# A change to a kernel

A Trainium2 kernel in Tile. Each change is traced through the code before it is run; then its result is given, and at the end why.

## The inputs

From the reference program:

~~~python
D_MODEL = 1024
BATCH = 1
SEQ = 1024
DEPTH = 1
HEAD_DIM = 64
GRID_W = 64
NA_HEADS = 8
NA_KH = 8
NA_KW = 16
DIL_CONFIGS = ((128, 1), (512, 4), (2048, 16))
DIL_HEADS_PER_GROUP = 4
DIL_HEADS = DIL_HEADS_PER_GROUP * len(DIL_CONFIGS)
DIL_QBLOCK = 64
ROT_DIM = HEAD_DIM // 4
ROPE_THETA = 500000.0
D_FF = -(-8 * D_MODEL // (3 * 256)) * 256
EPS = 1e-6
NEG_INF = -1e30
WA = NA_HEADS * HEAD_DIM
WB = DIL_HEADS * HEAD_DIM
WB_OUT = DIL_HEADS_PER_GROUP * HEAD_DIM
W_IN = 3 * WA + 3 * WB + 2 * D_MODEL
kernel_name = "hybrid_natten_dilated_gated_encoder"
f32 = jnp.float32
_drawn_inputs = setup_inputs
def setup_inputs(seed: int = 0) -> dict:
    key = jax.random.key(seed)
    ks = jax.random.split(key, 20)
    nrm = lambda k, shape, scale: jax.random.normal(k, shape, f32) * scale
    d = D_MODEL
    return {
        "x": nrm(ks[0], (BATCH, SEQ, d), 1.0),
        "c": nrm(ks[1], (BATCH, d), 1.0),
        "w_ada": nrm(ks[2], (DEPTH, d, 6 * d), 0.5 * d ** -0.5),
        "b_ada": nrm(ks[3], (DEPTH, 6 * d), 0.02),
        "g_norm1": 1.0 + nrm(ks[4], (DEPTH, d), 0.05),
        "g_norm2": 1.0 + nrm(ks[5], (DEPTH, d), 0.05),
        "w_in": nrm(ks[6], (DEPTH, d, W_IN), d ** -0.5),
        "b_gate": nrm(ks[7], (DEPTH, 2 * d), 0.02),
        "g_qa": 1.0 + nrm(ks[8], (DEPTH, HEAD_DIM), 0.05),
        "g_ka": 1.0 + nrm(ks[9], (DEPTH, HEAD_DIM), 0.05),
        "g_qb": 1.0 + nrm(ks[10], (DEPTH, HEAD_DIM), 0.05),
        "g_kb": 1.0 + nrm(ks[11], (DEPTH, HEAD_DIM), 0.05),
        "rpb": nrm(ks[12], (DEPTH, NA_HEADS, 2 * NA_KH - 1, 2 * NA_KW - 1), 0.1),
        "w_proj_a": nrm(ks[13], (DEPTH, WA, d), WA ** -0.5),
        "w_proj_b": nrm(ks[14], (DEPTH, WB_OUT, d), WB_OUT ** -0.5),
        "w_o": nrm(ks[15], (DEPTH, d, d), d ** -0.5),
        "w_ffn_in": nrm(ks[16], (DEPTH, d, 2 * D_FF), d ** -0.5),
        "w_ffn_out": nrm(ks[17], (DEPTH, D_FF, d), D_FF ** -0.5),
    }
def setup_inputs(seed=0):
    import zlib
    import numpy as np
    out = dict(_drawn_inputs(seed))
    spreads = {}
    factors = {'b_ada': 3.36,
     'g_norm1': 8.0,
     'g_norm2': 3.757,
     'b_gate': 8.0,
     'g_qa': 8.0,
     'g_ka': 8.0,
     'g_qb': 8.0,
     'g_kb': 8.0,
     'rpb': 8.0}
    for name, (base, spread) in spreads.items():
        noise = np.random.default_rng([zlib.crc32(name.encode()), seed]).standard_normal(out[name].shape)
        drawn = base * np.exp(spread * noise) if base else spread * noise
        out[name] = __import__('jax').numpy.asarray(drawn.astype(out[name].dtype))
    for name, factor in factors.items():
        out[name] = (out[name] * factor).astype(out[name].dtype)
    return out
~~~

## The kernel

This version passes the check below. Parts that the changes do not touch are left out, as marked.

~~~python
from contextlib import ExitStack
import numpy as np
import concourse.bass as bass
import concourse.tile as tile
from concourse import mybir
from concourse.masks import make_identity
from concourse._compat import with_exitstack
F32 = mybir.dt.float32
F32R = mybir.dt.float32r
AF = mybir.ActivationFunctionType
ALU = mybir.AluOpType
S = 1024
D = 1024
KT = 8
FF = 2816
FT = 22
HT = 11
EPS = 1e-6
NEG = -1e30
NRAW, NHL = 6, 10
NC, NE, HELD = 7, 13, 6
EARLY = tuple(i for k in range(5) for i in (k, k + HT))
LATE = (3, 4, 5, 6, 7)
MORD = (3, 4, 5, 6, 7, 2, 0, 1)
MSIG = {0: ((2, 0), (2, 1)), 1: ((0, 0), (0, 1)), 2: ((1, 0), (1, 1))}
MKEEP = {3: 3, 4: 4, 5: 5, 6: 6, 7: 7}
MSLOT = {4: 2, 5: 0, 6: 1}
NLAND = 22
W2C = {0: (0,), 1: (1,), 2: (2, 3), 3: (4,), 4: (5,), 5: (6, 7), 6: (8,), 7: (9,), 8: (10,)}
KFIRST, KLAST, OT = (3, 4, 2, 0, 5, 6, 1, 7), (2, 0, 1, 3, 4, 5, 6, 7), 3
PP, QT, AQ, AT, AV = 100, 0, 0, 0, 0
WARM = 40
XSQ = "avavaaaa"
XSC = "ddddvvvv"
XE = ("av", "vv", "aa", "aa", "vv", "aa", "va", "va")
@with_exitstack
def hybrid_layer(ctx: ExitStack, tc: tile.TileContext, x, colp, wada1, wada2, bada2, wqkv, wg, wpa, wpb,
                 wo, w1, w2, hgain, ropeg, rope, rbias, bmask, g2r, out):
    nc = tc.nc
    def pool(name, side, **kw):
        return tc.alloc_tile_pool(name=name, bufs=1, side=side, reuse_waits="tile", **kw)
    const = pool("const", "left")
    wp = pool("w", "left")
    ctx.enter_context(tc.manual_schedule(engines={mybir.EngineType.PE}))
    ps = tc.alloc_tile_pool(name="ps", bufs=2, space=bass.MemoryType.PSUM)
    mod_d = tc.dram_tile([4096], F32, name="mod_d")
    stat_d = tc.dram_tile([S, 24], F32, name="stat_d")
    u_d = tc.dram_tile([6, 128, S], F32, name="u_d")
    o_d = tc.dram_tile([6, 128, S], F32, name="o_d")
    v_d = tc.dram_tile([8, S, 128], F32, name="v_d")
    sig_d = tc.dram_tile([4, 2, 128, S], F32, name="sig_d")
    ga_d = tc.dram_tile([7, HT, 128, 512], F32, name="ga_d")
    w2_d = tc.dram_tile([4, HT, 128, 512], F32, name="w2_d")
    x2_d = tc.dram_tile([S, D], F32, name="x2_d")
    w1_d = tc.dram_tile([2, 4, 128, 512], F32, name="w1_d")
    e_d = tc.dram_tile([4, 2, 128, 512], F32, name="e_d")
    def bank(tag):
        return ps.tile([128, 512], F32, tag=tag, name="ps_" + tag)
    nc.scalar.preload_act_table_set("natural_log_exp_and_others")
    cp = const.tile([128, 72], F32, name="cp")
    nc.sync.dma_start(cp, colp)
    c_c, g1_c, g2_c = cp[:, 0:8], cp[:, 8:16], cp[:, 16:24]
    bsc1, bsh1 = cp[:, 24:32], cp[:, 32:40]
    bg_c = cp[:, 56:72]
    hg = const.tile([128, 4], F32, name="hg")
    nc.sync.dma_start(hg, hgain)
    ident = const.tile([128, 128], F32, name="ident")
    make_identity(nc, ident)
    ones = const.tile([128, 1], F32, name="ones")
    nc.vector.memset(ones, 1.0)
    eps = const.tile([128, 1], F32, name="eps")
    nc.vector.memset(eps, EPS)
    for i in (0, 2):
        nc.vector.scalar_tensor_tensor(hg[:, i:i + 1], hg[:, i:i + 1], 0.125, hg[:, i + 1:i + 2],
                                       op0=ALU.mult, op1=ALU.mult)
    cact = const.tile([128, 8], F32, name="cact")
    nc.scalar.activation(cact, c_c, AF.Exp, scale=-1.0)
    nc.vector.tensor_scalar(cact, cact, 1.0, None, op0=ALU.add)
    nc.vector.reciprocal(cact, cact)
    nc.vector.tensor_mul(cact, cact, c_c)
    bg1 = const.tile([128, 8], F32, name="bg1")
    nc.vector.scalar_tensor_tensor(bg1, bsc1, 1.0, g1_c, op0=ALU.add, op1=ALU.mult)
    def fview(ap):
        return ap.bitcast(F32)
    def wload(src, n):
        raw = wp.tile([128, 512], F32, tag="raw", bufs=NRAW, name="raw")
        nc.sync.dma_start(raw[:, :n], src)
        return raw[:, :n]
    def wsplit(r, eng=None):
        n = r.shape[1]
        hi = wp.tile([128, 512], F32R, tag="hi", bufs=NHL, name="whi")
        lo = wp.tile([128, 512], F32R, tag="lo", bufs=NHL, name="wlo")
        nc.scalar.activation(hi[:, :n], r, AF.Copy)
        (eng or nc.gpsimd).tensor_sub(lo[:, :n], r, fview(hi[:, :n]))
        return hi, lo
    def wslot(src, n):
        return wsplit(wload(src, n))
    def rstd(p, n, width, ss, tag):
        v = p.tile([128, width], F32, tag="rv", bufs=3, name="rv")
        y = p.tile([128, width], F32, tag="ry", bufs=3, name="ry")
        z = p.tile([128, width], F32, tag="rz", bufs=3, name="rz")
        nc.scalar.activation(y, ss, AF.Ln, scale=1.0 / n, bias=eps)
        nc.vector.tensor_scalar(v, ss, 1.0 / n, EPS, op0=ALU.mult, op1=ALU.add)
        nc.scalar.activation(y, y, AF.Exp, scale=-0.5)
        nc.vector.tensor_mul(z, y, v)
        nc.vector.scalar_tensor_tensor(z, z, -0.5, y, op0=ALU.mult, op1=ALU.mult)
        nc.vector.scalar_tensor_tensor(y, z, 1.5, y, op0=ALU.add, op1=ALU.mult)
        return y
    PASS = ((0, 0), (0, 1), (1, 0))
    h1p = pool("h1", "left")
    hT = [h1p.tile([128, KT, S], F32R, name="hT0")]
    xp_ = pool("xin", "left")
    ap_ = pool("attn", "right")
    wide = [128, S]
    c32 = ap_.tile([128, 256], F32, tag="sq", bufs=1, name="c32").rearrange("p (k n) -> p k n", k=8)
    nc.vector.memset(c32, 0.0)
    nc.vector.tensor_copy(c32[:, :, 0], cact)
    NBIG = 7
    def big(name, shape=None, dtype=F32):
        return ap_.tile(shape or wide, dtype, tag="big", bufs=NBIG, name=name)
    yT = [ap_.tile([128, 4, S], F32, tag="qk", bufs=2, name="yT") for _ in range(2)]
    land = [big("land") for _ in range(NBIG)]
    seq = [0]
    def landing():
        seq[0] += 1
        return land[(seq[0] - 1) % NBIG]
# ... lines 127 to 130 left out
    for t in range(8):
        xt = xp_.tile([128, S], F32, name=f"xt{t}")
        nc.sync.dma_start(xt, x[t * 128:(t + 1) * 128, :])
        xts.append(xt)
    wblk = {}
    def load_block(k):
        wblk[k] = [landing().rearrange("p (k n) -> p k n", k=4) for _ in range(2)]
        for hf in range(2):
            nc.sync.dma_start(wblk[k][hf], wada1[k, :, hf * 4:hf * 4 + 4, :])
    def unit_load(u, k):
        return wload(wqkv[u, :, k, :], 384)
    raw0 = []
    def start_load(k):
        if k < KT:
            load_block(k)
            raw0.append(unit_load(0, k))
    for k in range(3):
        start_load(k)
# ... lines 149 to 152 left out
    def x_squares(t):
        p, i = divmod(t, 2)
        if i == 0:
            ss2[p] = ap_.tile([128, 2], F32, tag="ss2", bufs=2, name="ss2")
        acc, junk = ss2[p][:, i:i + 1], hT[0][:, t, :]
        if XSQ[t] == "a":
            nc.scalar.activation(junk, xts[t], AF.Square, accum_out=acc)
        else:
            nc.vector.tensor_tensor_reduce(junk, xts[t], xts[t], 1.0, 0.0, ALU.mult, ALU.add, acc)
    def x_rstd(p):
        v, y, z = (ap_.tile([128, 2], F32, tag=f"xs{i}", bufs=2, name=f"xs{i}") for i in range(3))
        nc.scalar.activation(y, ss2[p], AF.Ln, scale=1.0 / D, bias=eps)
        nc.vector.tensor_scalar(v, ss2[p], 1.0 / D, EPS, op0=ALU.mult, op1=ALU.add)
        nc.scalar.activation(y, y, AF.Exp, scale=-0.5)
        nc.vector.tensor_mul(z, y, v)
        nc.vector.scalar_tensor_tensor(z, z, -0.5, y, op0=ALU.mult, op1=ALU.mult)
        nc.vector.scalar_tensor_tensor(y, z, 1.5, y, op0=ALU.add, op1=ALU.mult)
        xr[p] = y
    def x_scale(t):
        r = xr[t // 2][:, t % 2:t % 2 + 1]
        if XSC[t] == "d":
            xd[t] = ap_.tile([128, 128], F32, tag="stg", bufs=3, name="xd")
            nc.vector.tensor_scalar(xd[t], ident, r, None, op0=ALU.mult)
        else:
            nc.vector.tensor_scalar(xts[t], xts[t], r, None, op0=ALU.mult)
    def x_turn(t):
        for g in range(2):
            pt = xp[t, g] = bank("dvs"[t % 3])
            for i in range(4):
                src, dst = xts[t][:, (g * 4 + i) * 128:(g * 4 + i + 1) * 128], pt[:, i * 128:(i + 1) * 128]
                if XSC[t] == "d":
                    nc.tensor.matmul(dst, src, xd[t], start=True, stop=True)
                else:
                    nc.tensor.transpose(dst, src, ident)
    def x_evac(t, gs=(0, 1)):
        for g in gs:
            dst = yT[g][:, :, t * 128:(t + 1) * 128]
            src = xp[t, g].rearrange("p (k q) -> p k q", k=4)
            if XE[t][g] == "v":
                nc.vector.tensor_copy(dst, src)
            else:
                nc.scalar.activation(dst, src, AF.Copy)
    UNITS = [(0, 0), (0, 1), (1, 0), (1, 1), (2, 0), (2, 1), (3, 0), (3, 1), (3, 2), (3, 3)]
    def tok(part, k, t):
        return hT[part][:, k, t * 128:(t + 1) * 128]
    rtab = []
    def rope_tab():
        cs = ap_.tile([128, 4, 64], F32, tag="qn", bufs=5, name="cs").rearrange("p h (a b) -> p (h a) b", b=32)
        nc.sync.dma_start(cs, rope)
        tb = ap_.tile([128, 8, 2, 2, 16], F32, tag="rtab", bufs=1, name="rtab")
        for qk in range(2):
            for f in range(2):
                nc.gpsimd.tensor_tensor(tb[:, :, f, qk, :], cs[:, :, f * 16:f * 16 + 16],
                                        rg[:, qk, f, None, :].to_broadcast([128, 8, 16]), op=ALU.mult)
        return tb
    rg = const.tile([128, 2, 2, 16], F32, name="rg")
    nc.sync.dma_start(rg, ropeg)
    bm = ap_.tile([128, 512], F32, tag="bm", bufs=1, name="bmask")
# ... lines 211 to 213 left out
    def ada_row(c):
        pm = bank("t")
        nc.tensor.matmul(pm[0:1, :], ones, ada_acc[c], start=True, stop=True)
        row = wp.tile([1, 512], F32, tag="raw", bufs=NRAW, name="row")
        br = wp.tile([1, 512], F32, tag="raw", bufs=NRAW, name="brow")
        nc.sync.dma_start(br, bada2[:, c * 512:(c + 1) * 512])
        nc.vector.tensor_add(row, pm[0:1, :], br)
        nc.sync.dma_start(mod_d[c * 512:(c + 1) * 512].rearrange("(o n) -> o n", o=1), row)
    def ada_step():
# ... lines 223 to 233 left out
        if kk == 0:
            ada_acc[c] = ap_.tile([128, 512], F32, tag="acc2", bufs=1, name="acc2")
            nc.vector.tensor_scalar(ada_acc[c], wa, cact[:, 0:1], None, op0=ALU.mult)
        else:
            nc.vector.scalar_tensor_tensor(ada_acc[c], wa, cact[:, kk:kk + 1], ada_acc[c],
# ... lines 239 to 241 left out
    def proj_chunk(U, t, k):
        if k == 0:
            U.pd[t] = bank("d" if U.u else "t")
        pd = U.pd[t]
        for i, (a, b) in enumerate(PASS):
            nc.tensor.matmul(pd[:, :384], tok(a, k, t), U.w[k][b][:, :384],
                             start=(k == 0 and i == 0), stop=(k == KT - 1 and i == 2))
    def urgent(off):
        def deco(f):
            def g(*a):
                with tc.high_priority(off):
                    return f(*a)
            return g
        return deco
    @urgent(PP)
    def proj_post(U, t):
        pd = U.pd[t]
        qn = ap_.tile([128, 4, 64], F32, tag="qn", bufs=5, name="qn")
        U.qn[t] = qn
        pq = pd[:, :256].rearrange("p (h d) -> p h d", h=4)
        sq = ap_.tile([128, 256], F32, tag="sq", bufs=1, name="sq")
        nc.scalar.activation(sq, pd[:, :256], AF.Square)
        nc.scalar.activation(qn, pq, AF.Copy)
        ss = ap_.tile([128, 4], F32, tag="ss4", bufs=2, name="ss4")
        nc.vector.tensor_reduce(ss, sq.rearrange("p (h d) -> p h d", h=4), axis=mybir.AxisListType.X, op=ALU.add)
        r = rstd(ap_, 64, 4, ss, "q")
        nc.vector.tensor_tensor(qn, qn, r[:, :, None].to_broadcast([128, 4, 64]), op=ALU.mult)
        if U.kind < 3:
            ra = ap_.tile([128, 4, 16], F32, tag="ra", bufs=2, name="ra")
            rb = ap_.tile([128, 4, 16], F32, tag="rb", bufs=2, name="rb")
            tb = U.tab[:, t]
            v4 = lambda z: z.rearrange("p (a b) c -> p a b c", a=2)
            tv = lambda f, c0, c1: tb[:, f, :, None, c0:c1].to_broadcast([128, 2, 2, c1 - c0])
            nc.gpsimd.tensor_tensor(v4(ra), v4(qn[:, :, 0:16]), tv(0, 0, 16), op=ALU.mult)
            nc.gpsimd.tensor_tensor(v4(rb[:, :, 0:8]), v4(qn[:, :, 8:16]), tv(1, 0, 8), op=ALU.mult)
            nc.gpsimd.tensor_tensor(v4(rb[:, :, 8:16]), v4(qn[:, :, 0:8]), tv(1, 8, 16), op=ALU.mult)
            nc.gpsimd.tensor_tensor(qn[:, :, 0:16], ra, rb, op=ALU.add)
        if U.kind == 0:
            nc.scalar.activation(U.v[:, t, :], pd[:, 256:384], AF.Copy)
        else:
            vs = ap_.tile([128, 128], F32, tag="vs", bufs=2, name="vs")
            nc.scalar.activation(vs, pd[:, 256:384], AF.Copy)
            vd = v_d[U.u - 2]
            nc.sync.dma_start(vd[t * 128:(t + 1) * 128, :], vs)
            if t == 7 and U.kind == 1:
                vv = vd.rearrange("(h i r) d -> h i r d", h=2, r=4)
                uv = U.v.rearrange("p (r h) d -> p h r d", h=2)
                for j in range(2):
                    nc.sync.dma_start(uv[:, j], vv[j])
            elif t == 7 and U.kind == 2:
                nc.sync.dma_start(U.v, vd.rearrange("(i u) d -> i u d", u=8))
            elif t == 7:
                vv = vd.rearrange("(r j c) d -> j c r d", r=16, c=8)
                for j in range(8):
                    nc.sync.dma_start(U.v[:, j, :], vv[j])
    @urgent(QT)
    def qk_turn(U, t, tag="v"):
        qf = U.qn[t].rearrange("p h d -> p (h d)")
        pt = bank(tag)
        for i in range(2):
            nc.tensor.transpose(pt[:, i * 128:(i + 1) * 128], qf[:, i * 128:(i + 1) * 128], ident)
        g = hg[:, 0:1] if U.kind == 3 else hg[:, 2:3]
        ops = []
        for i in range(2):
            hi, lo = U.qk[2 * i], U.qk[2 * i + 1]
            src = pt[:, i * 128:(i + 1) * 128]
            if U.kind == 0:
                hi, lo = hi[:, t * 128:(t + 1) * 128], lo[:, t * 128:(t + 1) * 128]
            elif U.kind < 3:
                n = 4 * U.kind
                c = slice(t * 128 // n, (t + 1) * 128 // n)
                hi, lo = (z.rearrange("p (r i) -> p r i", r=n)[:, :, c] for z in (hi, lo))
                src = src.rearrange("p (i r) -> p r i", r=n)
            else:
                hi, lo = (z.rearrange("p (w r) -> p r w", r=16)[:, 2 * t:2 * t + 2] for z in (hi, lo))
                src = src.rearrange("p (r w) -> p r w", r=2)
            ops.append((hi, lo, src))
        (qh, ql, qs), (kh, kl, ks) = ops
        nc.scalar.activation(qh, qs, AF.Identity, scale=g)
        nc.scalar.activation(kh, ks, AF.Copy)
        nc.vector.scalar_tensor_tensor(ql, qs, g, fview(qh), op0=ALU.mult, op1=ALU.subtract)
        nc.vector.tensor_sub(kl, ks, fview(kh))
    def new_unit(u, w):
        U = Unit()
        U.kind, U.pair = UNITS[u]
        U.u = u
        U.w = w
        U.pd, U.qn = {}, {}
        qk = ap_.tile([128, 4, S], F32R, tag="qk", bufs=2, name="qk")
        U.qk = [qk[:, i, :] for i in range(4)]
        U.v = big("v", [128, 8, 128])
        if U.kind < 3:
            if not rtab:
                rtab.append(rope_tab())
            U.tab = rtab[0]
            U.st = ap_.tile([128, 9, 4], F32, tag="st", bufs=2, name="st")
        else:
            U.bias = []
            for h in range(2):
                b = big("rb", [128, 768])
                nc.sync.dma_start(b, rbias[U.pair * 2 + h])
                U.bias.append(b)
        return U
    class Item:
        pass
    def unit_items(U):
        o = u_d[U.kind * 2 + U.pair] if U.kind < 3 else o_d[U.pair]
        res = []
        def add(slot, item, q0, nq, kb0, nkb, masks, dst):
            I = Item()
            I.U, I.item, I.q0, I.nq, I.kb0, I.nkb, I.masks, I.dst = U, item, q0, nq, kb0, nkb, masks, dst
            I.P, I.PT, I.last = [None, None], [None, None], False
            res.append((slot, I))
        if U.kind == 0:
            for m in range(9):
                if m == 0:
                    mk = bm[:64, 128:256]
                    add(0, 0, 0, 64, 0, 1, (mk, mk), o[:, 0:64])
                elif m == 8:
                    mk = bm[:64, 64:192]
                    add(7, 8, 960, 64, 7, 1, (mk, mk), o[:, 960:1024])
                else:
                    mk = bm[:, 64:320]
                    add(m, m, 128 * m - 64, 128, m - 1, 2, (mk, mk), o[:, 128 * m - 64:128 * m + 64])
        elif U.kind == 1:
            for t in range(8):
                mk = bm[:, 128:384] if t % 2 == 0 else bm[:, 0:256]
                add(t, t, t * 128, 128, (t // 2) * 2, 2, (mk, mk), o[:, t * 128:(t + 1) * 128])
        elif U.kind == 2:
            for t in range(8):
                mk = bm2[:, :128]
                add(t, t, t * 128, 128, t, 1, (mk, mk), o[:, t * 128:(t + 1) * 128])
        else:
            for t in range(8):
                k0, k1 = max(t - 1, 0), min(t + 1, 7)
                c0 = 512 if t == 0 else (384 if t == 7 else 0)
                nk = (k1 - k0 + 1) * 128
                add(t, t, t * 128, 128, k0, k1 - k0 + 1, [b[:, c0:c0 + nk] for b in U.bias], o[:, t * 128:(t + 1) * 128])
        res[-1][1].last = True
        return res
    def at_scores(I):
        U, nq = I.U, I.nq
        nk = I.nkb * 128
        I.pS = [bank("s") for _ in range(2)]
        for i, (a, b) in enumerate(PASS):
            for h in range(2):
                hs = slice(h * 64, h * 64 + 64)
                nc.tensor.matmul(I.pS[h][:nq, :nk], U.qk[a][hs, I.q0:I.q0 + nq],
                                 U.qk[2 + b][hs, I.kb0 * 128:I.kb0 * 128 + nk], start=(i == 0), stop=(i == 2))
    @urgent(AQ)
    def at_qk(I, h):
        U, nq = I.U, I.nq
        nk = I.nkb * 128
        pS = I.pS[h]
        P = I.P[h] = ap_.tile([128, 384], F32, tag="p", bufs=4, name="P")
        if U.kind < 3:
            nm, sm = U.st[:nq, I.item, h:h + 1], U.st[:nq, I.item, 2 + h:3 + h]
        else:
            sx = ap_.tile([128, 3], F32, tag="sx", bufs=4, name="sx")
            nm, sm = sx[:nq, 0:1], sx[:nq, 1:2]
        nc.vector.tensor_tensor_reduce(P[:nq, :nk], pS[:nq, :nk], I.masks[h], -1.0, 3.0e38, ALU.add, ALU.min, nm)
        nc.scalar.activation(P[:nq, :nk], P[:nq, :nk], AF.Exp, scale=-1.0, bias=nm, accum_out=sm)
        if U.kind == 3:
            nc.vector.reciprocal(sx[:nq, 2:3], sm)
            nc.vector.tensor_scalar(P[:nq, :nk], P[:nq, :nk], sx[:nq, 2:3], None, op0=ALU.mult)
    @urgent(AT)
    def at_turn(I, h):
        nq, nkb = I.nq, I.nkb
        P = I.P[h]
        pt = bank("t")
        for i in range(nkb):
            nc.tensor.transpose(pt[:, i * 128:i * 128 + nq], P[:nq, i * 128:(i + 1) * 128], ident[:nq, :nq])
        PT = I.PT[h] = ap_.tile([128, 3, 128], F32, tag="pT", bufs=3, name="PT")
        src = pt.rearrange("p (b q) -> p b q", q=128)[:, :nkb, :nq]
        if h:
            nc.vector.tensor_copy(PT[:, :nkb, :nq], src)
        else:
            nc.scalar.activation(PT[:, :nkb, :nq], src, AF.Copy)
    @urgent(AV)
    def at_pv(I):
        U, nq, nkb = I.U, I.nq, I.nkb
# ... lines 423 to 428 left out
        st = ap_.tile([128, 128], F32, tag="stg", bufs=3, name="stg")
# ... lines 430 to 449 left out
    def combine_stats():
        sa = ap_.tile([128, 8, 3, 2, 4], F32, tag="sa", bufs=1, name="sa")
        nc.sync.dma_start(sa.rearrange("p t g a c -> p t (g a c)"), stat_d.rearrange("(t p) c -> p t c", p=128))
        nM = ap_.tile([128, 8, 2, 2], F32, tag="nM", bufs=1, name="nM")
        fe = ap_.tile([128, 3, 8, 2, 2], F32, tag="fe", bufs=1, name="fe")
        tw = ap_.tile([128, 8, 2, 2], F32, tag="tw", bufs=1, name="tw")
        tot = ap_.tile([128, 8, 2, 2], F32, tag="tot", bufs=1, name="tot")
# ... lines 457 to 471 left out
    def combine_prep(i):
# ... lines 473 to 475 left out
        ut = wp.tile([128, 512], F32, tag="raw", bufs=NRAW, name="ut")
# ... lines 477 to 488 left out
        fb = wp.tile([128, 4, 2, 64], F32, tag="raw", bufs=NRAW, name="fb")
        for hd in range(2):
            nc.vector.tensor_copy(fb[:, :, hd, :], cb["fe"][:, g, hf * 4:hf * 4 + 4, pr, hd, None]
                                  .to_broadcast([128, 4, 64]))
        cb[i] = (fb, ut, uv, cb["acc"])
# ... lines 494 to 501 left out
        def v(z):
            return z if g == 0 else z.rearrange("p (i r) -> p i r", r=n)
# ... lines 504 to 511 left out
    def mm_set(pb, wsl, src, ksrc, n, ntot, done, hs):
        for j in range(n):
            for i, (a, b) in enumerate(PASS):
                nc.tensor.matmul(pb, wsl[a][:, j * 128:(j + 1) * 128], src[b][:, ksrc + j, hs],
                                 start=(done == 0 and j == 0 and i == 0),
                                 stop=(done + j == ntot - 1 and i == 2))
    NPRE = 11
    def gate_w(i, br):
        if (i, br) not in gw:
            gw[i, br] = [wslot(wg[i, :, 8 * br + 4 * j:8 * br + 4 * j + 4, :], 512) for j in range(2)]
    def gate_pre(n):
# ... lines 523 to 525 left out
        def chunk(k):
            if k == 0:
                gate_w(i, br)
                st["p"] = bank("d")
            j, kk = divmod(k, 4)
            for q, (a, b) in enumerate(PASS):
                nc.tensor.matmul(st["p"], gw[i, br][j][a][:, kk * 128:(kk + 1) * 128], hT[b][:, k, hs],
                                 start=(k == 0 and q == 0), stop=(k == 7 and q == 2))
            if k == 7:
                if hf == 0:
                    gsig[i, br] = big("gsig")
                dst = gsig[i, br][:, hs]
                nc.scalar.activation(dst, st["p"], AF.Identity, bias=bg_c[:, 8 * br + i:8 * br + i + 1])
                nc.sync.dma_start(sig_d[i, br][:, hs], dst)
        return [lambda k=k: chunk(k) for k in range(8)]
    gw, gsig = {}, {}
    units = []
    ready = {}
    extra = {}
    w0 = []
    U = new_unit(0, w0)
    units.append(U)
    rowk = {}
    def ada_rows(k):
        if k >= KT:
            return
        pa = bank("t")
        for kk in range(8):
            j = 32 * (kk % 4)
            nc.tensor.matmul(pa[j:j + 32, :256], c32[:, kk, :], wblk[k][kk // 4][:, kk % 4, :],
                             start=(kk < 4), stop=(kk >= 4))
        start_load(k + 3)
        def copy():
            rowk[k] = ap_.tile([128, 384], F32, tag="p", bufs=4, name="rowk")[:, :256]
            nc.scalar.activation(rowk[k], pa[:, :256], AF.Copy)
        rowk[k] = copy
    sck = {}
    def ada_turn(k):
        ps_m = sck[k] = bank("t")
        for i in range(2):
            nc.tensor.matmul(ps_m[:, i:i + 1], rowk[k][:, i * 128:i * 128 + 128], ones, start=True, stop=True)
    def ada_cols(k):
        ps_m = sck[k]
        sc = sck[k] = ap_.tile([128, 2], F32, tag="sc", bufs=3, name="sc")
        nc.vector.scalar_tensor_tensor(sc[:, 0:1], ps_m[:, 0:1], g1_c[:, k:k + 1], bg1[:, k:k + 1],
                                       op0=ALU.mult, op1=ALU.add)
        nc.vector.tensor_add(sc[:, 1:2], ps_m[:, 1:2], bsh1[:, k:k + 1])
    def h_half(k, hf):
        sc = sck[k]
        hs = slice(hf * 512, hf * 512 + 512)
        y = yT[k // 4][:, k % 4, hs]
        nc.vector.tensor_scalar(y, y, sc[:, 0:1], sc[:, 1:2], op0=ALU.mult, op1=ALU.add)
        nc.scalar.activation(hT[0][:, k, hs], y, AF.Copy)
        if hf == 0:
            w0.append(wsplit(raw0[k]))
        nc.vector.tensor_sub(hT[1][:, k, hs], y, fview(hT[0][:, k, hs]))
    def start_chunk(k, ts):
        for t in ts:
            for i, (a, b) in enumerate(PASS):
                nc.tensor.matmul(U.pd[t][:, :384], tok(a, k, t), U.w[k][b][:, :384],
                                 start=(k == 0 and i == 0), stop=(k == KT - 1 and i == 2))
    x_squares(0)
    x_squares(1)
    x_rstd(0)
    x_scale(0)
    x_scale(1)
    x_turn(0)
    x_turn(1)
    x_squares(2)
    x_squares(3)
    x_evac(0, (0,))
    x_rstd(1)
    x_scale(2)
    x_scale(3)
    x_turn(2)
    x_turn(3)
    x_squares(4)
    x_squares(5)
    x_evac(0, (1,))
    x_evac(1, (0,))
    x_rstd(2)
    x_scale(4)
    x_scale(5)
    x_turn(4)
    x_evac(1, (1,))
    x_squares(6)
    x_squares(7)
    x_rstd(3)
    x_scale(6)
    x_scale(7)
    x_evac(2)
    x_evac(3)
    x_turn(5)
    ada_rows(0)
    rowk[0]()
    x_turn(6)
    ada_turn(0)
    ada_rows(1)
    x_evac(4)
    x_turn(7)
    ada_cols(0)
    xp_.release()
    h1l = pool("h1l", "left")
    hT.append(h1l.tile([128, KT, S], F32R, name="hT1"))
    x_evac(5)
    h_half(0, 0)
    rowk[1]()
    x_evac(6)
    x_evac(7)
    ada_turn(1)
    ada_rows(2)
    h_half(0, 1)
    rowk[2]()
    ada_cols(1)
    h_half(1, 0)
    h_half(1, 1)
    for tg, t in zip(["d", "d", "s", "s", "v", "v"], range(6)):
        U.pd[t] = bank(tg)
    for k in range(KT):
        start_chunk(k, (0, 1, 2))
        if k + 2 < KT:
            ada_turn(k + 2)
            ada_cols(k + 2)
            h_half(k + 2, 0)
            h_half(k + 2, 1)
        start_chunk(k, (3, 4, 5))
        if k + 3 < KT:
            ada_rows(k + 3)
            rowk[k + 3]()
    region.close()
    for t in range(6):
        proj_post(U, t)
    cur, prev, done = [], [], []
    raws = {}
    nextw = {}
    for n in range(6, 92):
        u, t = divmod(n, 8)
        if u < 10:
            if t == 0:
                units.append(new_unit(u, [nextw[u, k] for k in range(KT)]))
            U = units[u]
            chunks = [lambda k=k, U=U, t=t: proj_chunk(U, t, k) for k in range(KT)]
        elif n - 80 < NPRE:
            chunks = gate_pre(n - 80)
        else:
            chunks = []
        if u + 1 < 10:
            for k in ([0, 1, 2, 3, 4, 5, 6, 7] if n == 6 else [t] if u else []):
                raws[u + 1, k] = unit_load(u + 1, k)
            if t == 6:
                for k in range(2):
                    nextw[u + 1, k] = wsplit(raws[u + 1, k])
        if t == 2 and 1 <= u <= 10:
            for slot, I in unit_items(units[u - 1]):
                ready.setdefault(8 * u + 2 + slot, []).append(I)
        if n == 8 * 7 + 5:
            combine_stats()
        ci = n - (8 * 7 + 7)
        if 0 <= ci < 12:
            combine_prep(ci)
        done, prev, cur = prev, cur, ready.pop(n, [])
        def chunk():
            if chunks:
                chunks.pop(0)()
                k = 8 - len(chunks)
                if t == 7 and u + 1 < 10 and k < 8 and k >= 2:
                    nextw[u + 1, k] = wsplit(raws[u + 1, k], nc.vector if k % 2 else None)
        turns = [(units[0], tt) for tt in {8: (0, 1, 2), 9: (3, 4), 10: (5,), 11: (6,), 12: (7,)}.get(n, ())]
        if 10 <= n <= 81:
            turns.append((units[(n - 2) // 8], (n - 2) % 8))
        chunk()
        chunk()
        chunk()
        chunk()
        if n < 10:
            while chunks:
                chunk()
        for I in cur:
            at_scores(I)
            at_qk(I, 0)
            at_qk(I, 1)
        for I in done:
            at_pv(I)
        for q in turns:
            qk_turn(*q, "s" if n < 10 else "v")
        for I in prev:
            at_turn(I, 0)
            at_turn(I, 1)
        chunk()
        chunk()
        chunk()
        chunk()
        if n >= 8 and (t != 7 or u > 8) and ada_state["i"] < 65:
            ada_step()
        if 1 <= ci < 13:
            combine_step(ci - 1)
        while chunks:
            chunk()
        if u < 10:
            proj_post(U, t)
    for br in range(2):
        gate_w(3, br)
    ap_.release()
    sgp = pool("sig", "right")
    sig = {}
    def sig_tile(i, br):
        z = sgp.tile(wide, F32, tag="sg", bufs=10, name="sg")
        for hf in range(2):
            sig.setdefault((i, br, hf), z[:, hf * 512:hf * 512 + 512])
    for i in LATE:
        for br in range(2):
            sig_tile(i, br)
    sig[2, 1, 1] = sgp.tile([128, 512], F32, name="s2")
    lnd = pool("land", "right")
    def gates(i, br):
        gate_w(i, br)
        for hf in range(2):
            hs = slice(hf * 512, hf * 512 + 512)
            if i * 4 + br * 2 + hf < NPRE:
                continue
            pb = bank("ds"[br])
            for j in range(2):
                mm_set(pb, gw[i, br][j], hT, 4 * j, 4, 8, 4 * j, hs)
            nc.scalar.activation(sig[i, br, hf], pb, AF.Sigmoid, bias=bg_c[:, 8 * br + i:8 * br + i + 1])
    def sig_load(i, br, hf):
        if i * 4 + br * 2 + hf < NPRE:
            hs = slice(hf * 512, hf * 512 + 512)
            nc.sync.dma_start(sig[i, br, hf], sig_d[i, br][:, hs])
            nc.scalar.activation(sig[i, br, hf], sig[i, br, hf], AF.Sigmoid)
    mw = {}
    def merge_w(i):
        if i not in mw:
            mw[i] = wslot(wpa[i], 512), wslot(wpb[i], 256)
    def merge(i):
        merge_w(i)
        wa, wb = mw[i]
        for hf in range(2):
            hs = slice(hf * 512, hf * 512 + 512)
            ppa, ppb = bank("tv"[hf]), bank("ds"[hf])
            mm_set(ppa, wa, oT, 0, 4, 4, 0, hs)
            mm_set(ppb, wb, oT, 4, 2, 2, 0, hs)
# ... lines 767 to 772 left out
    def o_split():
        for pr in (4, 5, 0, 1, 2, 3):
            for hf in range(2):
                hs = slice(hf * 512, hf * 512 + 512)
                raw = wp.tile([128, 512], F32, tag="raw", bufs=NRAW, name="raw")
                nc.sync.dma_start(raw, o_d[pr][:, hs])
                hi, lo = oT[0][:, pr, hs], oT[1][:, pr, hs]
                if pr < 4:
                    hi, lo = (z[:, pr].rearrange("p (r w) -> p w r", r=16)[:, 32 * hf:32 * hf + 32] for z in oT)
                    raw = raw.rearrange("p (w r) -> p w r", r=16)
                nc.scalar.activation(hi, raw, AF.Copy)
                (nc.gpsimd if hf else nc.vector).tensor_sub(lo, raw, fview(hi))
    def w2_combos(k):
        b = {}
        for r in range(2):
            for c in range(2):
                b[r, c] = lnd.tile([128, 512], F32, tag="l", bufs=NLAND, name="l")
                nc.sync.dma_start(b[r, c], w2[(k + HT * r) * 128:(k + HT * r + 1) * 128, c * 512:c * 512 + 512])
        t1, t3, t2, t4 = b[0, 0], b[0, 1], b[1, 1], b[1, 0]
        nc.gpsimd.tensor_sub(t1, b[0, 1], b[0, 0])
# ... lines 793 to 797 left out
    def w1_combos(n, j):
        r = [lnd.tile([128, 512], F32, tag="l", bufs=NLAND, name="l") for _ in range(4)]
        for q in range(4):
            nc.sync.dma_start(r[q], w1[j, :, 4 * q:4 * q + 4, :])
        nc.vector.tensor_add(r[3], r[2], r[3])
        nc.gpsimd.tensor_sub(r[2], r[0], r[2])
        nc.vector.tensor_sub(r[0], r[3], r[0])
        nc.gpsimd.tensor_sub(r[1], r[1], r[0])
        for q, z in enumerate((r[3], r[0], r[2], r[1])):
            nc.sync.dma_start(w1_d[n, q], z)
    wow = {}
    def wo_raw(hf, k):
        return wload(wo[k * 128:(k + 1) * 128, hf * 512:hf * 512 + 512], 512)
    def wo_keep(k):
        hi, lo = (sgp.tile(wide, F32R, tag="sg", bufs=10, name="wr") for _ in range(2))
        for hf in range(2):
            hs = slice(hf * 512, hf * 512 + 512)
            raw = wo_raw(hf, k)
            nc.scalar.activation(hi[:, hs], raw, AF.Copy)
            nc.gpsimd.tensor_sub(lo[:, hs], raw, fview(hi[:, hs]))
            wow[hf, k] = hi[:, hs], lo[:, hs]
    def wo_slot(k):
        for hf in range(2):
            wow[hf, k] = wsplit(wo_raw(hf, k), nc.vector if hf else None)
    GS = [(2, 1)] + [(i, br) for i in LATE for br in range(2)]
    for n, z in enumerate(GS):
        for y in GS[n:n + 3]:
            gate_w(*y)
        gates(*z)
        for k in W2C.get(n, ()):
            w2_combos(k)
        if n in (3, 6):
            w1_combos(n // 6, EARLY[n // 6])
        if n == max(W2C):
            lnd.release()
            op_ = pool("o", "right")
            oT = [op_.tile([128, 6, S], F32R, name=f"oT{i}") for i in range(2)]
# ... lines 835 to 838 left out
    h2T = [h2p.tile([128, KT, S], F32R, name=f"h2T{i}") for i in range(2)]
    for n, i in enumerate(MORD):
        for z in MORD[n:n + 2]:
            merge_w(z)
        merge(i)
        for z in MSIG.get(n, ()):
            sig_tile(*z)
            for hf in range(2):
# ... lines 847 to 857 left out
    for nm, off in (("gt1", 0), ("sc2", 2048), ("sh2", 1024)):
        rows[nm] = wop.tile(wide, F32, name=nm)
        nc.sync.dma_start(rows[nm], mod_d[off:off + 1024].rearrange("(o n) -> o n", o=1).to_broadcast([128, 1024]))
    g2row = tmp.tile(wide, F32, tag="tm", bufs=4, name="g2row")
# ... lines 862 to 865 left out
    def o_post(t, pbs):
        xt = wop.tile(wide, F32, tag="x", bufs=3, name="xt")
        nc.sync.dma_start(xt, x[t * 128:(t + 1) * 128, :])
        tm = tmp.tile(wide, F32, tag="tm", bufs=4, name="tm")
        ss2 = wop.tile([128, 2], F32, tag="ss2", bufs=3, name="ss2")
        ss = wop.tile([128, 1], F32, tag="ss", bufs=3, name="ss")
# ... lines 872 to 883 left out
        pend[t] = tm
    def o_turn(t):
        tm = pend.pop(t)
        for g in range(2):
            pt = bank("t")
            for i in range(4):
                k = g * 4 + i
                nc.tensor.transpose(pt[:, i * 128:(i + 1) * 128], tm[:, k * 128:(k + 1) * 128], ident)
            hi = h2T[0][:, g * 4:g * 4 + 4, t * 128:(t + 1) * 128]
            lo = h2T[1][:, g * 4:g * 4 + 4, t * 128:(t + 1) * 128]
            src = pt.rearrange("p (k q) -> p k q", k=4)
            nc.scalar.activation(hi, src, AF.Copy)
            nc.vector.tensor_sub(lo, src, fview(hi))
    for t in range(8):
        pbs = [bank("dsv"[t % 3]) for _ in range(2)]
        ko = KFIRST if t == 0 else (KLAST if t == 7 else range(KT))
        for n, k in enumerate(ko):
# ... lines 901 to 904 left out
            if n == OT and t > 1:
                o_turn(t - 2)
        o_post(t, pbs)
    wj = {}
    gt = {}
    def silu_up(j, hf, a, up):
        sg = gt[j, hf] = half_tile("e", NE)
        nc.scalar.activation(sg, a, AF.Sigmoid)
        nc.vector.tensor_mul(sg, sg, a)
        nc.gpsimd.tensor_mul(sg, sg, up)
        r, k = divmod(j, HT)
        n = {(0, 0): 0, (1, 0): 1, (1, 1): 2}.get((r, hf))
        if n is not None:
            nc.sync.dma_start(ga_d[n, k], sg)
        if r == 1 and hf == 1:
            a11, a21, a12, a22 = (gt[z] for z in ((k, 0), (k, 1), (j, 0), (j, 1)))
            nc.gpsimd.tensor_add(a22, a21, a22)
            nc.gpsimd.tensor_sub(a21, a11, a21)
            nc.gpsimd.tensor_sub(a11, a22, a11)
            nc.vector.tensor_sub(a12, a12, a11)
            for n, z in enumerate((a22, a11, a21, a12)):
                nc.sync.dma_start(ga_d[3 + n, k], z)
    def blk(k, c):
        return [z[:, 4 * k:4 * k + 4, 512 * c:512 * c + 512] for z in h2T]
    def half_tile(tag, bufs):
        return (ep if tag == "e" else cpl).tile([128, 512], F32, tag=tag, bufs=bufs, name=tag)
    def t_columns(n):
        def cols(k, c):
            return [z[:, 4 * k:4 * k + 4, 512 * c + 128 * n:512 * c + 128 * n + 128] for z in h2T]
        y = {}
        for i, kc in enumerate(((0, 1), (0, 0), (1, 1), (1, 0))):
            y[kc] = half_tile("c", NC).rearrange("p (k q) -> p k q", k=4)
            hi, lo = cols(*kc)
            (nc.gpsimd if i % 2 else nc.vector).tensor_add(y[kc], fview(hi), fview(lo))
        y11, y12, y21, y22 = y[0, 0], y[0, 1], y[1, 0], y[1, 1]
        nc.vector.tensor_sub(y11, y12, y11)
        nc.vector.tensor_sub(y12, y22, y12)
        nc.vector.tensor_sub(y22, y22, y11)
        nc.gpsimd.tensor_sub(y21, y21, y22)
        for i, z in enumerate((y11, y22, y12, y21)):
            hi, lo = (t[:, :, 128 * n:128 * n + 128] for t in tb[i])
            nc.scalar.activation(hi, z, AF.Copy)
            (nc.gpsimd if i == 3 else nc.vector).tensor_sub(lo, z, fview(hi))
    nprod = [0]
    def prod_bank(tag=None):
        nprod[0] += 1
        return bank(tag or "tvds"[nprod[0] % 4])
    def prod_k(pb, w, b, k):
        for i, (p, q) in enumerate(PASS):
            nc.tensor.matmul(pb, w[p][:, k * 128:(k + 1) * 128], b[q][:, k],
                             start=(k == 0 and i == 0), stop=(k == 3 and i == 2))
    def prod(w, b, tag=None):
        pb = prod_bank(tag)
        for k in range(4):
            prod_k(pb, w, b, k)
        return pb
    def first_weights(j):
        for q, nm in ((0, "w11"), (1, "w12")):
            wj[j, nm] = wslot(w1[j, :, 4 * q:4 * q + 4, :], 512)
    def late_weights(j):
        if j in EARLY[:2]:
            n = EARLY.index(j)
            wj[j, "x2"] = wslot(w1_d[n, 1], 512)
            wj[j, "x3"] = wsplit(wload(w1_d[n, 2], 512), nc.vector)
            wj[j, "x1"] = wslot(w1_d[n, 0], 512)
            wj[j, "w22"] = wsplit(wload(w1[j, :, 12:16, :], 512), nc.vector)
            wj[j, "x4"] = wslot(w1_d[n, 3], 512)
            return
        r = {q: wload(w1[j, :, 4 * q:4 * q + 4, :], 512) for q in (0, 2, 3, 1)}
        s1, s2 = (wp.tile([128, 512], F32, tag="raw", bufs=NRAW, name="ws") for _ in range(2))
        nc.vector.tensor_add(s1, r[2], r[3])
        nc.vector.tensor_sub(s2, s1, r[0])
        if j not in EARLY:
            wj[j, "w11"] = wsplit(r[0])
        wj[j, "x2"] = wsplit(s2, nc.vector)
        if j not in EARLY:
            wj[j, "w12"] = wsplit(r[1])
        s3, s4 = r[2], s2
        nc.gpsimd.tensor_sub(s3, r[0], s3)
        wj[j, "x3"] = wsplit(s3, nc.vector)
        wj[j, "x1"] = wsplit(s1)
        wj[j, "w22"] = wsplit(r[3])
        nc.gpsimd.tensor_sub(s4, r[1], s4)
        wj[j, "x4"] = wsplit(s4, nc.vector)
    cs = {}
    def first_prods(j, tags=(None, None)):
        wj[j, "p"] = prod(wj[j, "w11"], blk(0, 0), tags[0]), prod(wj[j, "w12"], blk(1, 0), tags[1])
    def first_out(j):
        p1, p2 = wj[j, "p"]
        away = j in EARLY[HELD:]
        c11, c12 = cs[j] = [half_tile(*(("c", NC) if away else ("e", NE))) for _ in range(2)]
        nc.scalar.activation(c12, p1, AF.Copy)
        nc.vector.tensor_add(c11, c12, p2)
        if away:
            for n, z in enumerate(cs.pop(j)):
                nc.sync.dma_start(e_d[EARLY.index(j) - HELD, n], z)
    def first_back(j):
        cs[j] = [half_tile("e", NE) for _ in range(2)]
        for n, z in enumerate(cs[j]):
            nc.sync.dma_start(z, e_d[EARLY.index(j) - HELD, n])
    MIX = ("x2", 1), ("x3", 2), ("x1", 0), ("w22", 3)
    def pair_out(j):
        c11, c12 = cs[j]
        p = (prod(wj[j, nm], tb[n]) for nm, n in MIX)
        nc.vector.tensor_add(c12, c12, next(p))
        c21 = half_tile("c", NC)
        c22 = half_tile("c", NC)
        nc.vector.tensor_add(c21, c12, next(p))
        p5 = next(p)
        nc.vector.tensor_add(c22, c21, p5)
        nc.vector.tensor_add(c12, c12, p5)
        nc.vector.tensor_add(c21, c21, next(p))
        silu_up(j, 0, c11, c21)
        p3 = prod(wj[j, "x4"], blk(1, 1))
        nc.vector.tensor_add(c12, c12, p3)
        silu_up(j, 1, c12, c22)
    for j in EARLY[:4]:
        first_weights(j)
    first_prods(EARLY[0], "vv")
    o_turn(6)
    first_prods(EARLY[1], "ds")
    first_prods(EARLY[2], "ds")
    first_prods(EARLY[3], "vv")
    o_turn(7)
    tmp.release()
    wop.release()
    sgp.release()
    ep = pool("e", "right")
    tps, tb = [], [blk(0, 1)]
    for n in range(1, 4):
        tps.append(pool(f"t{n}", "right"))
        tb.append([tps[-1].tile([128, 4, 512], F32R, name=f"t{n}{i}") for i in range(2)])
        if n == 1:
            cpl = pool("c", "right")
            tps.append(cpl)
    for n, j in enumerate(EARLY):
        if n > 3:
            first_weights(j)
            first_prods(j)
        first_out(j)
        if 2 < n < 7:
            t_columns(n - 3)
    for j in EARLY[:2]:
        late_weights(j)
    for j in EARLY + tuple(i for k in range(len(EARLY) // 2, HT) for i in (k, k + HT)):
        if j not in EARLY[:2]:
            late_weights(j)
        if j in EARLY[HELD:]:
            first_back(j)
        elif j not in cs:
            first_prods(j)
            first_out(j)
        pair_out(j)
    for p in tps[::-1] + [ep]:
        p.release()
    h2p.release()
    fp = pool("f2", "left")
    gt2 = fp.tile(wide, F32, name="gt2")
    nc.sync.dma_start(gt2, mod_d[3072:4096].rearrange("(o n) -> o n", o=1).to_broadcast([128, 1024]))
    def w2blk(r, c, k):
        return w2[(k + HT * r) * 128:(k + HT * r + 1) * 128, c * 512:c * 512 + 512]
    PRODS = ((0, lambda k: w2blk(0, 0, k)), (4, lambda k: w2_d[1, k]), (1, lambda k: w2blk(1, 0, k)),
             (5, lambda k: w2_d[2, k]), (3, lambda k: w2_d[0, k]), (2, lambda k: w2_d[3, k]),
             (6, lambda k: w2blk(1, 1, k)))
    LASTK = 3
    def operands(n, k):
        a, b = wload(ga_d[PRODS[n][0], k], 512), wload(PRODS[n][1](k), 512)
        return wsplit(a, nc.vector), wsplit(b, nc.vector if k == HT - 1 or (n == 6 and k > 4) else None)
    def blocks(name):
        return [fp.tile([128, 512], F32, name=f"{name}{m}") for m in range(4)]
    def prod2(n):
        pb = [bank(("ds", "vt")[n % 2][m // 2]) for m in range(4)]
        last = LASTK if n == 6 else 0
        def mm(k, m, o):
            for i, (a, b) in enumerate(PASS):
                nc.tensor.matmul(pb[m], o[0][a][:, m * 128:(m + 1) * 128], o[1][b],
                                 start=(k == 0 and i == 0), stop=(k == HT - 1 and i == 2))
        for k in range(HT - last):
            o = operands(n, k)
            for m in range(4):
                mm(k, m, o)
        ops = {k: operands(n, k) for k in range(HT - last, HT)}
        for m in range(4):
            for k in ops:
                mm(k, m, ops[k])
        return pb
    def finish(rh, c, z, last=None):
        cs = slice(c * 512, c * 512 + 512)
        for m in range(4):
            t = rh * 4 + m
            xt = fp.tile([128, 512], F32, tag="x2", bufs=4, name="x2")
            nc.sync.dma_start(xt, x2_d[t * 128:(t + 1) * 128, cs])
            nc.vector.tensor_mul(z[m], z[m], gt2[:, cs])
            nc.gpsimd.tensor_add(z[m], z[m], xt)
            if last is None:
                nc.sync.dma_start(out[t * 128:(t + 1) * 128, cs], z[m])
    c11, c12, c21, c22 = (blocks(z) for z in ("c11", "c12", "c21", "c22"))
    p1 = prod2(0)
    for m in range(4):
        nc.scalar.activation(c11[m], p1[m], AF.Copy)
    p6 = prod2(1)
    for m in range(4):
        nc.vector.tensor_add(c12[m], c11[m], p6[m])
    p2 = prod2(2)
    for m in range(4):
        nc.vector.tensor_add(c11[m], c11[m], p2[m])
    finish(0, 0, c11)
    p7 = prod2(3)
    for m in range(4):
        nc.vector.tensor_add(c21[m], c12[m], p7[m])
    p5 = prod2(4)
    for m in range(4):
# ... lines 1117 to 1125 left out
    for m in range(4):
        tm = fp.tile([128, 512], F32, tag="tm", bufs=4, name="tmf")
# ... lines 1128 to 1134 left out
_INS = ["x", "colp", "wada1", "wada2", "bada2", "wqkv", "wg", "wpa", "wpb", "wo", "w1", "w2", "hgain", "ropeg",
        "rope", "rbias", "bmask", "g2r"]
_OUTS = [((1, 1024, 1024), "float32")]
def _tables():
    f = np.float32
    p = np.arange(128)
    t = np.arange(8)
    pos = t[None, :] * 128 + p[:, None]
    inv = np.power(500000.0, -(np.arange(8) * 2.0) / 16).astype(f)
    ang = (pos.astype(f)[..., None] * inv).astype(f).astype(np.float64)
    c, s = np.cos(ang).astype(f), np.sin(ang).astype(f)
    rope = np.concatenate([c, c, -s, s], -1)
    bm = np.full((128, 512), NEG, f)
    col = np.arange(384)
    bm[:, :384][np.abs(col[None, :] - p[:, None] - 128) <= 64] = 0.0
    bm[:, 384:][(p[:, None] % 2) == (p[None, :] % 2)] = 0.0
    qr, qc, kr, kc = p[:, None] % 16, p[:, None] // 16, p[None, :] % 16, p[None, :] // 16
    r0 = np.clip(qr - 4, 0, 8)
    okr = (kr >= r0) & (kr < r0 + 8)
    ro = np.clip(kr - qr + 7, 0, 14)
    idx = []
    for d, j in ((-1, 3), (0, 3), (1, 3), (-1, 7), (0, 3), (1, 0)):
# ... lines 1157 to 1159 left out
        co = np.clip(k - q + 15, 0, 30)
        idx.append(np.where(ok, ro * 31 + co, 15 * 31))
    return rope, bm, np.concatenate(idx, 1)
def kernel(**inputs):
# ... lines 1164 to 1169 left out
    def cols(a):
        return a.reshape(-1, 128).T
    def panels(w, n):
        k = w.shape[0] // 128
        return w.reshape(k, 128, -1, n).transpose(2, 1, 0, 3)
# ... lines 1175 to 1181 left out
    a["bada2"] = ba[2048:6144].reshape(1, 4096)
    units = []
    for g in range(3):
        for pr in range(2):
            c0 = 1536 + g * 256 + pr * 128
            units.append([c0, c0 + 768, c0 + 1536])
    for pr in range(4):
        units.append([pr * 128, 512 + pr * 128, 1024 + pr * 128])
    wr = wi.reshape(8, 128, -1)
    a["wqkv"] = np.stack([np.concatenate([wr[:, :, c:c + 128] for c in u], 2).transpose(1, 0, 2) for u in units])
    a["wg"] = np.concatenate([panels(wi[:, 3840:4864], 128), panels(wi[:, 4864:5888], 128)], 2)
    a["wpa"] = panels(v["w_proj_a"][0], 128)
# ... lines 1194 to 1210 left out
    for name in _INS:
        z = np.ascontiguousarray(a[name])
        arrays[f"in_{name}_dram"] = z
        args.append(nc.dram_tensor(f"in_{name}_dram", z.shape, _mybir.dt.from_np(z.dtype), kind="ExternalInput").ap())
    for i, (shape, dtype) in enumerate(_OUTS):
        args.append(nc.dram_tensor(f"out_{i}_dram", shape, _mybir.dt.from_np(np.dtype(dtype)),
# ... lines 1217 to 1222 left out
~~~

## The check

Each version is built for the chip and then run in the instruction-level simulator with its race detector on. The run must end, and the outputs must be finite and agree with the reference within bounds. A version can fail by a data race, a semaphore race, a deadlock, NaN or inf, wrong values, a read of memory that it has not written, or a refusal by the build. The simulator fills memory that was never written with NaN and refuses most reads of bytes that still belong to an earlier tile. Tile gives a tile its slot at its first write; tiles of one tag take their slots in the order in which the code first writes them, while other ready work may be reordered; a deadlock over slots is found when the kernel is built.

## Change 1, to the kernel above

~~~diff
--- before.py
+++ after.py
@@ -19,7 +19,8 @@
 NEG = -1e30
 NRAW, NHL = 6, 10
 NC, NE, HELD = 7, 13, 6
-EARLY = tuple(i for k in range(5) for i in (k, k + HT))
+EARLY = tuple(i for k in range(6) for i in (k, k + HT))
+EBANK = ("vv", "ds", "ds", "vv", "ds", "tt", "ds", "vv", "ds", "tt", "ds", "vv")
 LATE = (3, 4, 5, 6, 7)
 MORD = (3, 4, 5, 6, 7, 2, 0, 1)
 MSIG = {0: ((2, 0), (2, 1)), 1: ((0, 0), (0, 1)), 2: ((1, 0), (1, 1))}
@@ -53,7 +54,7 @@
     w2_d = tc.dram_tile([4, HT, 128, 512], F32, name="w2_d")
     x2_d = tc.dram_tile([S, D], F32, name="x2_d")
     w1_d = tc.dram_tile([2, 4, 128, 512], F32, name="w1_d")
-    e_d = tc.dram_tile([4, 2, 128, 512], F32, name="e_d")
+    e_d = tc.dram_tile([6, 2, 128, 512], F32, name="e_d")
     def bank(tag):
         return ps.tile([128, 512], F32, tag=tag, name="ps_" + tag)
     nc.scalar.preload_act_table_set("natural_log_exp_and_others")
@@ -331,9 +332,7 @@
         U.qk = [qk[:, i, :] for i in range(4)]
         U.v = big("v", [128, 8, 128])
         if U.kind < 3:
-            if not rtab:
-                rtab.append(rope_tab())
-            U.tab = rtab[0]
+            U.tab = rtab[0] if rtab else None
             U.st = ap_.tile([128, 9, 4], F32, tag="st", bufs=2, name="st")
         else:
             U.bias = []
@@ -652,6 +651,9 @@
         if k + 3 < KT:
             ada_rows(k + 3)
             rowk[k + 3]()
+        if k == 3:
+            rtab.append(rope_tab())
+            U.tab = rtab[0]
     region.close()
     for t in range(6):
         proj_post(U, t)
@@ -690,7 +692,7 @@
                 k = 8 - len(chunks)
                 if t == 7 and u + 1 < 10 and k < 8 and k >= 2:
                     nextw[u + 1, k] = wsplit(raws[u + 1, k], nc.vector if k % 2 else None)
-        turns = [(units[0], tt) for tt in {8: (0, 1, 2), 9: (3, 4), 10: (5,), 11: (6,), 12: (7,)}.get(n, ())]
+        turns = [(units[0], tt) for tt in {8: (0,), 9: (1, 2), 10: (3, 4), 11: (5,), 12: (6,), 13: (7,)}.get(n, ())]
         if 10 <= n <= 81:
             turns.append((units[(n - 2) // 8], (n - 2) % 8))
         chunk()
@@ -1020,12 +1022,10 @@
         silu_up(j, 1, c12, c22)
     for j in EARLY[:4]:
         first_weights(j)
-    first_prods(EARLY[0], "vv")
-    o_turn(6)
-    first_prods(EARLY[1], "ds")
-    first_prods(EARLY[2], "ds")
-    first_prods(EARLY[3], "vv")
-    o_turn(7)
+    for n in range(3):
+        first_prods(EARLY[n], EBANK[n])
+        if n != 1:
+            o_turn(6 + n // 2)
     tmp.release()
     wop.release()
     sgp.release()
@@ -1040,10 +1040,11 @@
     for n, j in enumerate(EARLY):
         if n > 3:
             first_weights(j)
-            first_prods(j)
+        if n > 2:
+            first_prods(j, EBANK[n])
         first_out(j)
-        if 2 < n < 7:
-            t_columns(n - 3)
+        if 1 < n < 6:
+            t_columns(n - 2)
     for j in EARLY[:2]:
         late_weights(j)
     for j in EARLY + tuple(i for k in range(len(EARLY) // 2, HT) for i in (k, k + HT)):
~~~

### Trace

1. Hunks in order.
 - `EARLY` grows from 10 to 12 entries: 0, 11, 1, 12, 2, 13, 3, 14, 4, 15, 5, 16. `EBANK` names two PSUM tags per entry.
 - `e_d` grows to 6 blocks of two 128×512 halves.
 - `new_unit` stops calling `rope_tab()`; `U.tab` becomes `rtab[0] if rtab else None`.
 - The call moves to trip k == 3 of the start loop, touching tags "qn" (`cs`) and "rtab".
 - The unit 0 turn table goes from {8: 0,1,2; 9: 3,4; 10: 5; 11: 6; 12: 7} to {8: 0; 9: 1,2; 10: 3,4; 11: 5; 12: 6; 13: 7}. It touches tag "qn" and banks "s" and "v".
 - `first_prods` of entries 0 to 2 stays early, with `o_turn(6)` and `o_turn(7)`; entry 3 moves into the later loop.
 - That loop uses `EBANK[n]` for n > 2 and calls `t_columns(n - 2)` for n = 2 to 5.

2. `e_d` indices. `first_out` spills `j in EARLY[HELD:]` at `EARLY.index(j) - HELD`, which is 0 to 5 for 3, 14, 4, 15, 5, 16. That matches six blocks, and `first_back` reads the same index. The last loop adds k from `len(EARLY) // 2` = 6 to 10, so every j from 0 to 21 occurs once. The two `w1_d` users, `EARLY[:2]` = 0 and 11, are unchanged. Closed.

3. Is `U.tab` None when first used? Unit 0 is made with an empty `rtab`, so it holds None. At k == 3 the code runs `rtab.append(rope_tab())` and `U.tab = rtab[0]`, and `U` is still unit 0 there. The first use, `tb = U.tab[:, t]` in `proj_post`, comes after the loop. Units 1 to 5 are created from n = 8 on and take `rtab[0]`. `rg` is filled by `nc.sync.dma_start(rg, ropeg)` long before. The GpSimd multiplies have SBUF operands only, as the PSUM page of the Trainium skill demands. Closed.

4. "qn" slots: `bufs=5`. In code order the tiles are `cs`, unit 0's q0 to q5 (the loop after `region.close()`), q6 at n = 6, q7 at n = 7, then unit 1's r0 at n = 8, r1 at n = 9, r2 at n = 10. A q tile is last read by the two transposes of its `qk_turn`. `cs` is freed once the four table products are done.
 - Start: `cs` and q0 to q3 fill five slots; q4 takes over from `cs`.
 - q5 needs the turn of q0 (n = 8), q6 that of q1 (n = 9), q7 that of q2 (n = 9).
 - After the turns of n = 9 the five slots hold q3, q4, q5, q6, q7.
 - r0, written by `proj_post(U, 0)` of unit 1, needs the turn of q3, now at n = 10.
 - In the old table q3 and q4 were turned at n = 9, so r0 and r1 had slots before n = 10 started.

 The question is whether anything on TensorE ahead of the n = 10 turns needs r0 to have been written.

5. "d" banks: two ("ps" has `bufs=2`). `bank("d" if U.u else "t")` gives unit 1 tag "d". The users are unit 0's pd[0] and pd[1] from the start loop, then unit 1's pd[0] at n = 8, pd[1] at n = 9, pd[2] at n = 10. Unit 0's pd[6] and pd[7] use "t".
 - pd[0] and pd[1] of unit 0 are released by `proj_post` 0 and 1, whose q0 and q1 had slots at once. The n = 8 and n = 9 chunks can therefore run.
 - The n = 10 chunk k = 0 writes a third unit 1 tile. It needs unit 1's pd[0] to have been read out.
 - One reader of that pd[0] is `nc.scalar.activation(qn, pq, AF.Copy)`, whose output is r0.

6. TensorE order at n = 10 (u = 1, t = 2). `tc.manual_schedule(engines={mybir.EngineType.PE})` keeps TensorE in written order. Eight chunks are prepared. Four `chunk()` calls come first; `if n < 10: while chunks` does not apply. Then `at_scores` of item 0, `at_pv` of nothing, then `for q in turns`, holding (unit 0, 3), (unit 0, 4), (unit 1, 0). So the first matmul of pd[2] comes before the transposes of q3. The chain is:
 - pd[2]'s first matmul waits for a "d" bank, hence for unit 1's pd[0] to be released;
 - that waits for the Copy into r0;
 - r0 waits for one of the slots of q3 to q7;
 - q3's release waits for `qk_turn(units[0], 3)`, which TensorE reaches only after pd[2]'s matmul.

 This is a closed cycle.

7. Could another slot free the chain? q4 is turned at n = 10, q5 at 11, q6 at 12, q7 at 13, none earlier than q3. `cs` is already counted as freed, for q4. Could r0 go first by reordering? Tiles of one tag are first written in code order, so r0 stands behind q7, and ahead of it are exactly eight q tiles with three turned. `tc.high_priority` in `proj_post` changes priority, not the number of slots. The other "d" tile, unit 1's pd[1], is worse off: its post writes r1, after r0. Nothing breaks the cycle.

8. Checking that q0 to q7 get in at all: q5 to q7 need turns at n = 8 and 9 with tag "s". Those banks were held by pd[2] and pd[3], read out into q2 and q3, which had slots. Unit 0's pd[4] and pd[5] in "v" are read into q4 and q5. TensorE does reach n = 10. The left-out lines of `ada_step` could add waits, but they cannot add a "qn" slot or turn q3 on the printed path.

9. The remaining places. The early products: entry 0 in "vv", 1 and 2 in "ds", which is two "d" and two "s" tiles. Entry 3's "vv" follows `first_out` of entry 0. Entry 5's "tt" follows `o_turn(7)`, issued at n == 2 since 6 + 2 // 2 = 7. `t_columns(0)` comes after it. Held "e" tiles number 12 of 13; spills use "c" from n = 6 on, after the last `t_columns(3)` at n = 5. Weights of four entries use 8 of 10 "hi" slots. Nothing fails here on the printed lines.

10. Do unit 0's attention items read `qk` columns before the later turns write them? Item m runs at n = 10 + m and needs blocks up to m; block 3 is turned at n = 10, block 7 at n = 13, item 3 at n = 13. Written order is kept, so no stale read.

11. Weighing. One fault stands, and it holds on every schedule: the delayed turns leave five "qn" tiles live when unit 1's first post needs a sixth, while TensorE waits on a "d" bank ahead of the turn that would free one. Slot deadlocks are found at build, so the forecast is a deadlock before any simulated value appears.

Verdict before the run: it deadlocks (chance of passing: 4 in 100).

### Result

The version deadlocked.

~~~text
DeadlockException: Deadlock detected!
Tile whi_1646 (needed by I-1648, InstActivation from kernel.py::94) is waiting for a slot of tag 'hi' of pool 'w' (bufs=10); all of that tag's slots are held by whi_1002, whi_1009, whi_1539, whi_1543, whi_911, whi_915, whi_974, whi_981, whi_988, whi_995.
Tile raw_1753 (needed by I-1754, InstDMACopy from kernel.py::88) is waiting for a slot of tag 'raw' (without tag= or offset=, a tile's tag is its name) of pool 'w' (bufs=6); all of that tag's slots are held by raw_1168, raw_1256, raw_1343, raw_1440, raw_1537, raw_1637.
Tile ps_d_1170 (needed by I-1171, InstMatmult from kernel.py::248) is waiting for a slot of tag 'd' of pool 'ps' (bufs=2); all of that tag's slots are held by ps_d_1044, ps_d_1105.
Tile qn_1080 (needed by I-1083, InstActivation from kernel.py::265) is waiting for a slot of tag 'qn' (without tag= or offset=, a tile's tag is its name) of pool 'attn' (bufs=5); all of that tag's slots are held by qn_1016, qn_826, qn_849, qn_872, qn_944.
If the tiles on a line above must be live at the same time, raise bufs= for their tag or give some of them another tag.
  line 1219, in kernel: with _tile.TileContext(nc, schedule_with_timeline_sim=True) as tc:
~~~

## Trying a fix

Step 6 found it: ps_d_1170 is unit 1's pd[2], ps_d_1044 and ps_d_1105 its pd[0] and pd[1], qn_1080 is r0, and the five "qn" holders are q3 to q7. Turning q3 at n = 9 frees r0's slot before TensorE needs it, without enlarging the pool.

~~~diff
--- before.py
+++ after.py
@@ -693,5 +693,5 @@
                 if t == 7 and u + 1 < 10 and k < 8 and k >= 2:
                     nextw[u + 1, k] = wsplit(raws[u + 1, k], nc.vector if k % 2 else None)
-        turns = [(units[0], tt) for tt in {8: (0,), 9: (1, 2), 10: (3, 4), 11: (5,), 12: (6,), 13: (7,)}.get(n, ())]
+        turns = [(units[0], tt) for tt in {8: (0,), 9: (1, 2, 3), 10: (4,), 11: (5,), 12: (6,), 13: (7,)}.get(n, ())]
         if 10 <= n <= 81:
             turns.append((units[(n - 2) // 8], (n - 2) % 8))
~~~

After n = 9 only q4 to q7 stay live, so r0 fits and releases pd[0] for n = 10. There q4 and r0 are turned, admitting r1 and r2; q5 and r1 at n = 11 admit r3 and r4. Each "d" bank is read out before its next user. No space is added. The remaining risk is an unprinted use of a "t" or "s" bank near n = 9, or a second fault hidden in the longer early products. Chance of passing: 85 in 100.

The patched version passed the check.

The run confirms that turning q3 at n = 9 cures the fault and that the rest of change 1 passes with it, though the patched version was not run on a chip. It gives up only that turn's delay; the other delayed turns, the later rope table and the longer `EARLY` stay. The one run does not prove the forecast's slot order at later trips. No other printed place needs mending.

## Why change 1 failed

When all slots of its tag are held, a tile waits until a holder of its tag is released, and high priority adds no slot. The code's manual schedule keeps TensorE in written order, so a turn cannot pass a blocked matmul. The passing kernel was protected because it turned 3 and 4 at n = 9, which gave unit 1's first two posts their slots before n = 10.

On a chip. The build stops while the instructions are being ordered, so no program exists and nothing reaches a chip.

The trace in hindsight. Step 6 decided it, resting on the slot counts of steps 4 and 5, and these hold. One detail of step 10 is false by the code: item 8 has slot 7, so it runs at n = 17, not 18, and reads block 7; the step's conclusion stands. The result settles the doubt of step 8, that q5 to q7 do get in. The trace did not foresee the 'hi' and 'raw' waits, which went away with the repair and so followed from the same cycle. Step 8 set aside the left-out `ada_step` lines, and the patched version passed with them. The patched version also ran the places of steps 9 and 10, with one turn moved a trip earlier, and nothing failed there. The trace named no second fault, and the run showed none.

To carry over. When a change delays the reader that frees a rotating slot, count the live tiles at each trip against `bufs`, then check whether the in-order engine meets, before that reader, an instruction whose own slot depends on the next tile.
